# A change to a kernel

A Trainium2 kernel in raw Bass. Each change is traced through the code before it is run; then its result is given, and at the end why.

## The inputs

From the reference program:

~~~python
D_MODEL = 1024
BATCH = 1
SEQ = 256
DEPTH = 2
CHUNK = 64
Q_BLOCK = 128
HEAD_DIM = 64
A_HEADS = 8
A_KV_HEADS = 2
A_WINDOW = 128
A_WINDOW_CHUNKS = A_WINDOW // CHUNK
B_HEADS = 8
FORGET_BIAS_INIT = 2.0
C_HEADS = D_MODEL // (2 * HEAD_DIM)
A_Q = A_HEADS * HEAD_DIM
A_KV = A_KV_HEADS * HEAD_DIM
B_W = B_HEADS * HEAD_DIM
EVEN_IN = A_Q + 2 * A_KV + 3 * B_W + B_HEADS
EVEN_MIX = A_Q + B_W
C_QK = 2 * C_HEADS * HEAD_DIM
C_V = C_HEADS * 2 * HEAD_DIM
ODD_IN = 2 * C_QK + C_V
D_FF = 2816
N_EXPERTS = 8
TOP_K = 2
D_FF_EXPERT = 3584
MOE_BLOCK = 256
N_EVEN = (DEPTH + 1) // 2
N_ODD = DEPTH // 2
ALPHA = (2.0 * DEPTH) ** 0.25
BETA = (8.0 * DEPTH) ** -0.25
LN_EPS = 1e-5
RMS_EPS = 1e-5
NEG_INF = -1e30
kernel_name = "hybrid_swa_fox_diffattn_moe_deepnorm"
_drawn_inputs = setup_inputs
def setup_inputs(seed: int = 0) -> dict:
    key = jax.random.key(seed)
    ks = iter(jax.random.split(key, 32))
    def nrm(shape, scale):
        return scale * jax.random.normal(next(ks), shape, jnp.float32)
    D = D_MODEL
    return {
        "x": nrm((BATCH, SEQ, D), 1.0),
        "e_w_in": nrm((N_EVEN, D, EVEN_IN), D ** -0.5),
        "e_b_forget": FORGET_BIAS_INIT + nrm((N_EVEN, B_HEADS), 0.1),
        "e_sinks": nrm((N_EVEN, A_HEADS), 0.5),
        "e_w_out": nrm((N_EVEN, EVEN_MIX, D), BETA * EVEN_MIX ** -0.5),
        "e_ln1_g": 1.0 + nrm((N_EVEN, D), 0.02),
        "e_ln1_b": nrm((N_EVEN, D), 0.02),
        "e_w_gate": nrm((N_EVEN, D, D_FF), D ** -0.5),
        "e_w_up": nrm((N_EVEN, D, D_FF), D ** -0.5),
        "e_w_down": nrm((N_EVEN, D_FF, D), BETA * D_FF ** -0.5),
        "e_ln2_g": 1.0 + nrm((N_EVEN, D), 0.02),
        "e_ln2_b": nrm((N_EVEN, D), 0.02),
        "o_w_in": nrm((N_ODD, D, ODD_IN), D ** -0.5),
        "o_lambda_q1": nrm((N_ODD, HEAD_DIM), 0.1),
        "o_lambda_k1": nrm((N_ODD, HEAD_DIM), 0.1),
        "o_lambda_q2": nrm((N_ODD, HEAD_DIM), 0.1),
        "o_lambda_k2": nrm((N_ODD, HEAD_DIM), 0.1),
        "o_subln_g": 1.0 + nrm((N_ODD, 2 * HEAD_DIM), 0.02),
        "o_w_out": nrm((N_ODD, C_V, D), BETA * C_V ** -0.5),
        "o_ln1_g": 1.0 + nrm((N_ODD, D), 0.02),
        "o_ln1_b": nrm((N_ODD, D), 0.02),
        "o_w_router": nrm((N_ODD, D, N_EXPERTS), D ** -0.5),
        "o_w_gate": nrm((N_ODD, N_EXPERTS, D, D_FF_EXPERT), D ** -0.5),
        "o_w_up": nrm((N_ODD, N_EXPERTS, D, D_FF_EXPERT), D ** -0.5),
        "o_w_down": nrm((N_ODD, N_EXPERTS, D_FF_EXPERT, D), BETA * D_FF_EXPERT ** -0.5),
        "o_ln2_g": 1.0 + nrm((N_ODD, D), 0.02),
        "o_ln2_b": nrm((N_ODD, D), 0.02),
    }
def setup_inputs(seed=0):
    import zlib
    import numpy as np
    out = dict(_drawn_inputs(seed))
    spreads = {}
    factors = {'e_b_forget': 64.0,
     'e_sinks': 8.0,
     'o_lambda_q1': 3.264,
     'o_lambda_k1': 5.007,
     'o_lambda_q2': 3.233,
     'o_lambda_k2': 4.407,
     'o_subln_g': 7.521,
     'o_ln2_g': 7.793,
     'o_ln2_b': 7.844}
    for name, (base, spread) in spreads.items():
        noise = np.random.default_rng([zlib.crc32(name.encode()), seed]).standard_normal(out[name].shape)
        drawn = base * np.exp(spread * noise) if base else spread * noise
        out[name] = __import__('jax').numpy.asarray(drawn.astype(out[name].dtype))
    for name, factor in factors.items():
        out[name] = (out[name] * factor).astype(out[name].dtype)
    return out
~~~

## The kernel

This version passes the check below. Parts that the changes do not touch are left out, as marked.

~~~python
from contextlib import ExitStack
import numpy as np
import concourse.bass as bass
from concourse import mybir
ALU = mybir.AluOpType
ACT = mybir.ActivationFunctionType
AX_X = mybir.AxisListType.X
F32 = mybir.dt.float32
F32R = mybir.dt.float32r
I32 = mybir.dt.int32
P = 128
D = 1024
TOK = 256
TB = TOK // P
# ... lines 15 to 21 left out
D_FFE = 3584
# ... lines 23 to 28 left out
EC = D_FFE // 512
# ... lines 30 to 35 left out
PER_EXP = 6 * EC
SPLIT_AHEAD = 3
N_MOE = N_EXP * PER_EXP
# ... lines 39 to 41 left out
assert N_DENSE % DENSE_SLOTS == 0 and PER_EXP % SLOTS == 0
assert N_DENSE % SPLIT_AHEAD == 0 and PER_EXP % SPLIT_AHEAD == 0
FFN_ORDER = []
for _c in range(FC):
    FFN_ORDER += [("gate", _c), ("up", _c)] + ([("down", _c - 1)] if _c else [])
FFN_ORDER.append(("down", FC - 1))
# ... lines 48 to 56 stand in the diff
GROUPS = [("A", 0, 0), ("A", 1, 0), ("B", 0, 0), ("B", 1, 0),
          ("C", 0, 0), ("C", 1, 0), ("C", 0, 1), ("C", 1, 1)]
TR_BEFORE = [0]
for _kind, _qblk, _map in GROUPS:
    TR_BEFORE.append(TR_BEFORE[-1] + (2 * (_qblk + 1) if _kind != "C" or _map == 1 else 0))
# ... lines 62 to 64 left out
def hidden_after(what, c):
    if what == "up" and c in (0, FC - 1):
        return c
    if what == "down" and c + 1 < FC - 1:
# ... lines 69 to 74 left out
        return k % DENSE_SLOTS, k // DENSE_SLOTS + 1
    return moe_slot(k - N_DENSE)
def moe_slot(m):
    s = (m + DENSE_SLOTS) % SLOTS
# ... lines 79 to 85 stand in the diff
    with ExitStack() as ctx:
        def sb(name, shape, dt=F32):
            return ctx.enter_context(nc.sbuf_tensor(name, shape, dt))
        def sem(name):
            return ctx.enter_context(nc.semaphore(name))
# ... lines 91 to 94 left out
        acc = sb("acc", [P, TB, D])
        xt = sb("xt", [P, KT, 2, TOK], F32R)
        xth, xtl = xt[:, :, 0, :], xt[:, :, 1, :]
        hth = sb("hth", [P, 512], F32R)
        htl = sb("htl", [P, 512], F32R)
        htmp = sb("htmp", [P, 512])
# ... lines 101 to 103 left out
        ohot_t = sb("ohot_t", [P, TOK], F32R)
# ... lines 105 to 123 left out
        cum_rows = nc.dram_tensor("cum_rows", (8, TOK), F32, kind="Internal").ap()
# ... lines 125 to 129 left out
        x_rows = nc.dram_tensor("x_rows", (TOK, D), F32, kind="Internal").ap()
        extra = raw[:, DENSE_SLOTS * UNIT:]
        qa = extra[:, 0:1024].rearrange("p (b t) -> p b t", t=TOK)
        ka = extra[:, 1024:1536].rearrange("p (b t) -> p b t", t=TOK)
        qb = extra[:, 1536:2560].rearrange("p (b t) -> p b t", t=TOK)
        kb = extra[:, 2560:3584].rearrange("p (b t) -> p b t", t=TOK)
        ve = extra[:, 3584:4864].rearrange("p (t n) -> p t n", t=TB)
        fz = extra[:, 5376:5520].rearrange("p (i n) -> p i n", n=16)
        qo = extra[:, 0:2048].rearrange("p (b t) -> p b t", t=TOK)
        ko = extra[:, 2048:4096].rearrange("p (b t) -> p b t", t=TOK)
        vo = extra[:, 4096:6144].rearrange("p (t n) -> p t n", t=TB)
        S = [extra[:, 6144 + 2048 * i:8192 + 2048 * i].rearrange("p (h n) -> p h n", h=8) for i in range(2)]
        spare = biasb[:, :, :].rearrange("p h n -> p (h n)")
        xg = spare[:, 2048:3072]
# ... lines 144 to 146 left out
        def hidden(c):
            if c < FC - 1:
                return [t[:, :].rearrange("p (k n) -> p k n", k=2) for t in (hth, htl)]
            return xth[:, 0:2, :], xtl[:, 0:2, :]
        cum_t = biasb[0:8, 0, 0:TOK]
# ... lines 152 to 155 left out
        gate_sum = htmp[:, :].rearrange("p (k n) -> p k n", k=2)
        up_sum = work[:, 256:768].rearrange("p (k n) -> p k n", k=2)
        picked = [spare[:, D * i:D * i + D] for i in range(3)] + [y]
        xo = raw[:, (LAST_SLOT + 1) * UNIT:(LAST_SLOT + 2) * UNIT].rearrange("p (t n) -> p t n", t=TB)
        bias = work[:, 0:B_END]
        xt_plain = [spare[:, 2048 - D * tb:3072 - D * tb].rearrange("p (k n) -> p k n", k=KT) for tb in range(TB)]
        lam_in = extra[:, 5520:5712].rearrange("p (i n) -> p i n", n=DH)
        lam_in2 = biasb[:, 0, 0:DH]
        ohot = work[:, 1024:1280].rearrange("p (t s) -> p t s", t=TB)
# ... lines 165 to 177 stand in the diff
            return ps[5 + nn][:, :].rearrange("p (k n) -> p k n", k=4)
        rt = [spare[:, 16 * i:16 * i + 16].rearrange("p (t n) -> p t n", t=TB) for i in range(16)]
        r1 = [spare[:, 256 + 2 * i:258 + 2 * i] for i in range(9)]
        ident = con[:, C_ID:C_ID + 128]
# ... lines 182 to 185 left out
        ps = [ctx.enter_context(nc.psum_tensor(f"ps{i}", [P, 512], F32)) for i in range(8)]
# ... lines 187 to 257 left out
        g0_ps = sem("first_gather_parts_in_psum")
        g0_hi = sem("first_gather_parts_hi_ready")
        flag_rdy = sem("flag_ready")
        m_silu = sem("expert_silu")
        m_h = sem("expert_hidden")
# ... lines 263 to 268 stand in the diff
        pick_in = sem("picked_rows_in")
        zeros_rdy = sem("zeros_ready")
        slots_zero = sem("x_slots_zeroed")
        x_to_rdy = sem("x_slot_rows_known")
        x_put = sem("x_put_to_slots")
# ... lines 274 to 328 left out
        def _(sp):
# ... lines 330 to 334 left out
            sp.dma_start(x[:, 1, :], x_in[0, P:TOK, :]).then_inc(x_here[1], 16)
# ... lines 336 to 354 left out
            with sp.Fori(0, N_EXP - 1) as e:
                for j in range(PER_EXP):
# ... lines 357 to 359 left out
                    sp.wait_ge(lo_rdy, e * PER_EXP + (N_DENSE + j + 1))
                    load(w_moe[e * PER_EXP + (SLOTS + j)], moe_slot(SLOTS + j)[0])
            for m in range(SLOTS + (N_EXP - 1) * PER_EXP, N_MOE):
                if m == SLOTS + (N_EXP - 1) * PER_EXP + 4:
# ... lines 364 to 375 left out
            with sp.If(more > 0):
# ... lines 377 to 379 left out
                with sp.Fori(N_EXP, 2 * N_EXP - 1) as e:
                    for j in range(PER_EXP):
                        sp.wait_ge(lo_rdy, e * PER_EXP + (N_DENSE + j + 1))
                        load(w_moe[(e - N_EXP) * PER_EXP + (SLOTS + j)], moe_slot(SLOTS + j)[0])
                for m in range(SLOTS + (N_EXP - 1) * PER_EXP, N_PASS1):
# ... lines 385 to 391 left out
        def _(pool):
            pool.wait_ge(q0_hi, 1)
            pool.tensor_tensor(wlo[:, 0, 0:UNIT // 4], raw[:, 0:UNIT // 4], whi[:, 0, 0:UNIT // 4].bitcast(F32),
                               ALU.subtract).then_inc(q0_lo, 1)
# ... lines 396 to 416 left out
            def gather_rows(n):
                pool.wait_ge(ix_rdy, n - (N_EXP - 1))
                pool.wait_ge(ga_ps, n)
                pool.indirect_dma_start(out=xg, out_offset=None, in_=x_rows[:, :],
                                        in_offset=bass.IndirectOffsetOnAxis(ap=slot_tok[:, 0:1], axis=0),
                                        bounds_check=TOK - 1, oob_is_err=False).then_inc(ga_in, 16)
# ... lines 423 to 425 left out
            for tb in range(TB):
                pool.wait_ge(src_rdy, 7 + tb)
                pool.tensor_copy(acc[:, tb, :].rearrange("p (q k r) -> p q k r", q=4, k=KT),
# ... lines 429 to 431 left out
            for i in range(2 * TB):
                pool.indirect_dma_start(out=x_slots[:, :],
                                        out_offset=bass.IndirectOffsetOnAxis(ap=x_to[:, i:i + 1], axis=0),
                                        in_=acc[:, i // 2, :], in_offset=None,
                                        bounds_check=N_EXP * P - 1, oob_is_err=False).then_inc(x_put, 16)
            pool.wait_ge(x_put, 16 * 2 * TB)
            for n in range(1, N_EXP):
                pool.wait_ge(ga_ps, n)
                for q in range(4):
# ... lines 441 to 446 stand in the diff
            for i in range(2 * TB):
                pool.indirect_dma_start(out=picked[i], out_offset=None, in_=y_rows[:, :],
                                        in_offset=bass.IndirectOffsetOnAxis(ap=pick_row[:, i:i + 1], axis=0),
                                        bounds_check=N_EXP * P - 1, oob_is_err=False).then_inc(pick_in, 16)
# ... lines 451 to 463 left out
        def _(pe):
# ... lines 465 to 472 left out
            def turn(t, tiles=range(4), wait=True):
                src = acc if t in (1, 4) else x
# ... lines 475 to 498 left out
            def to_rows(k, bank, t=None, blocks=range(2)):
                h, l = as_cols(whi, k), as_cols(wlo, k)
                for b in blocks:
                    for kt in range(KT):
# ... lines 503 to 505 left out
                        r = three(ps[bank][:, b * TOK:(b + 1) * TOK], h[:, kt, c], l[:, kt, c],
                                  xth[:, kt, :], xtl[:, kt, :], kt == 0, kt == KT - 1)
                return r
            def to_rows_wide(k, bank, t=None):
                h, l = as_cols(whi, k), as_cols(wlo, k)
                for b in range(2):
                    for kt in range(KT):
# ... lines 513 to 516 left out
                        r = mm(ps[bank + b][:, 0:TOK], l[:, kt, c], xth[:, kt, :], start=False, stop=kt == KT - 1)
# ... lines 518 to 530 left out
            def to_cols(k, bank, n, blocks=range(TB)):
                h, l = as_cols(whi, k), as_cols(wlo, k)
                for tb in blocks:
                    for kt in range(KT):
# ... lines 535 to 539 left out
                        r = three(ps[bank][:, tb * 256:tb * 256 + n], xth[:, kt, t], xtl[:, kt, t],
                                  h[:, kt, 0:n], l[:, kt, 0:n], kt == 0, kt == KT - 1)
                return r
            def to_halves(k, second, seen, i):
                h, l = as_half(whi, k), as_half(wlo, k)
                for tb in range(TB):
# ... lines 546 to 548 left out
                    for n in range(4):
                        kt = 4 * second + n
                        r = three(ps[4 + tb][:, :], xth[:, kt, t], xtl[:, kt, t], h[:, n, :], l[:, n, :],
# ... lines 552 to 603 left out
            def cumulate():
# ... lines 605 to 608 left out
                o = ps[7][0:8, 0:TOK]
                mm(o[:, 0:P], logf[:, 0, :], tri, start=True, stop=True)
                mm(o[:, P:TOK], logf[:, 0, :], ones, start=True, stop=False)
                mm(o[:, P:TOK], logf[:, 1, :], tri, start=False, stop=True).then_inc(cum_ps, 1)
# ... lines 613 to 713 left out
            def down(c, tb, k):
# ... lines 715 to 727 left out
            for i, (what, c) in enumerate(FFN_ORDER):
# ... lines 729 to 742 left out
                else:
                    if c:
                        pe.wait_ge(f_gate if what == "gate" else f_up, c)
# ... lines 746 to 822 left out
            def scatter(n, tb):
# ... lines 824 to 826 left out
                for nn in range(2):
# ... lines 828 to 831 left out
                    mm(bank[:, :], ohot_t[:, tb * P:(tb + 1) * P], out_half(xth, nn), start=True, stop=False)
                    mm(bank[:, :], ohot_t[:, tb * P:(tb + 1) * P], out_half(xtl, nn),
                       start=False, stop=True).then_inc(sc_ps, 1)
            def scatter_last(n, nn):
# ... lines 836 to 843 left out
                for tb in range(TB):
                    mm(ps[TAIL_BANKS[2 * nn + tb]][:, :], ohot_t[:, tb * P:(tb + 1) * P], out_half(xth, nn),
# ... lines 846 to 848 left out
                for tb in range(TB):
                    mm(ps[TAIL_BANKS[2 * nn + tb]][:, :], ohot_t[:, tb * P:(tb + 1) * P], out_half(xtl, nn),
                       start=False, stop=True).then_inc(tail_ps, 1)
            def expert(e, last=False, again=False):
                def hidden_t(c):
                    pe.wait_ge(m_h, e * EC + (c + 1))
                    if c == 0 and again:
                        pe.wait_ge(sc_acc, e * 4 - (4 * N_EXP - 4))
                    for i in range(4):
                        r = pe.transpose(ps[4][:, i * P:(i + 1) * P], htmp[:, i * P:(i + 1) * P], ident)
                    r.then_inc(m_tr, 1)
                def down(c, half, j, r2, n):
                    hh, hl = expert_hidden(c, 2 * half + r2)
                    cc = slice(n * 512, n * 512 + 512)
                    return three(ps[5 + n][:, :], hh, hl, as_rows(whi, j)[:, r2, cc], as_rows(wlo, j)[:, r2, cc],
                                 c == 0 and half == 0 and r2 == 0, c == EC - 1 and half == 1 and r2 == 1)
                for j, (what, c, half) in enumerate(EXP_ORDER):
# ... lines 866 to 870 left out
                    pe.wait_ge(lo_rdy, e * PER_EXP + (N_DENSE + j + 1))
                    if what == "down":
                        if half == 0:
                            pe.wait_ge(m_lo, e * EC + (c + 1))
                        if c == 0 and half == 0:
                            pe.wait_ge(ye_rdy, e * 2 + 1)
                        if last and j == PER_EXP - 2:
                            for r2 in range(2):
                                r = down(c, 0, j, r2, 0)
                        elif last and j == PER_EXP - 1:
                            for r2 in range(2):
                                r = down(c, 1, j, r2, 0)
                            r.then_inc(y_half, 1)
                            for r2 in range(2):
                                r = down(c, 0, j - 1, r2, 1)
                            scatter_last(N_EXP, 0)
                            for r2 in range(2):
                                r = down(c, 1, j, r2, 1)
                        else:
                            for i in range(4):
                                r = down(c, half, j, i // 2, i % 2)
                    else:
                        bank = ps[(0 if what == "gate" else 2) + c % 2]
                        h, l = as_half(whi, j), as_half(wlo, j)
                        for i in range(4):
                            kt = 4 * half + i
                            r = three(bank[:, :], xth[:, kt, 0:P], xtl[:, kt, 0:P], h[:, i, :], l[:, i, :],
                                      kt == 0, kt == KT - 1)
                    r.then_inc(w_used, 1)
                    if j == 1 and again:
                        scatter(e, 0)
                    if j == 3 and again:
                        scatter(e, 1)
                    if j == 5 and (last or again):
                        if again:
                            pe.wait_ge(sc_acc, e * 4 - (4 * N_EXP - 3))
                        else:
                            pe.wait_ge(oh_rdy, 2)
                        for tb in range(TB):
                            r = pe.transpose(ps[7][:, tb * P:(tb + 1) * P], ohot[:, tb, :], ident)
                        r.then_inc(oht_ps, 1)
# ... lines 912 to 920 stand in the diff
            first_gather()
            with pe.Fori(0, N_EXP - 1) as e:
                expert(e)
            expert(N_EXP - 1, True)
# ... lines 925 to 927 left out
            with pe.If(more > 0):
# ... lines 929 to 931 left out
                with pe.Fori(N_EXP, 2 * N_EXP) as e:
                    expert(e, again=True)
# ... lines 934 to 938 left out
        def _(act):
            A = act.activation
            def hi(wait, used, j, slot):
# ... lines 942 to 944 left out
                A(unit(whi, j), raw[:, slot * UNIT:(slot + 1) * UNIT], ACT.Copy).then_inc(hi_rdy, 1)
# ... lines 946 to 951 left out
            def turned(t, tiles=range(4)):
                for i in tiles:
                    tb, half, bank = tile_of(t, i)
                    act.wait_ge(xt_ps, 4 * t + i + 1)
                    A(xt_plain[tb][:, 4 * half:4 * half + 4, :] if t == 5 else
                      xth[:, 4 * half:4 * half + 4, tb * P:(tb + 1) * P],
                      ps[bank][:, :].rearrange("p (k n) -> p k n", k=4), ACT.Copy,
# ... lines 959 to 966 left out
            def norm_root(n, tb):
                st = stats[:, tb, :]
                act.wait_ge(mean_rdy, 2 * n + tb + 1)
                link(A(spare[:, 1024:2048], acc[:, tb, :], ACT.Square, bias=st[:, 3:4], accum_out=st[:, 4:5]))
# ... lines 971 to 991 left out
            def probs_out(g):
# ... lines 993 to 997 left out
                for half in range(2):
                    for kt in range(GROUPS[g][1] + 1):
# ... lines 1000 to 1002 left out
                        A(PT[g][:, kt, half * 512:(half + 1) * 512], ps[prob_banks(g)[n % 2]][:, :],
                          ACT.Copy).then_inc(pt_ev, 1)
# ... lines 1005 to 1019 left out
            def evac_values(o, i, pair):
                for tb in range(TB):
# ... lines 1022 to 1025 left out
                    A(o[:, tb, :], ps[4 + tb][:, :], ACT.Copy).then_inc(in_ev, 1)
            def evac_even(i):
# ... lines 1028 to 1033 left out
                if i == 0:
                    A(ve[:, :, 0:A_KV], b[:, :, 0:A_KV], ACT.Copy)
                    r = A(fz[:, 0, :].rearrange("p (t n) -> p t n", t=TB), b[:, :, A_KV:A_KV + 8], ACT.Copy)
                elif i < 3:
                    for s in range(2):
                        blk = 2 * (i - 1) + s
                        r = A(qa[:, blk, :], b[:, s, :], ACT.Copy, scale=con[:, C_QS + blk:C_QS + blk + 1])
                elif i == 3:
                    A(ka[:, 0, :], b[:, 0, :], ACT.Copy)
                    A(ka[0:64, 1, :], b[64:128, 0, :], ACT.Copy)
                    r = A(ka[64:128, 1, :], b[0:64, 0, :], ACT.Copy)
                elif i < 6:
                    r = A(qb[:, 2 * (i - 4):2 * (i - 4) + 2, :], b, ACT.Copy, scale=DH ** -0.5)
                else:
                    r = A(kb[:, 2 * (i - 6):2 * (i - 6) + 2, :], b, ACT.Copy)
                r.then_inc(in_ev, 1)
            def evac_odd(i):
# ... lines 1051 to 1058 left out
                if i % 4 < 2:
                    for s in range(2):
                        r = A(qo[:, blk + s, :], b[:, s, :], ACT.Copy,
                              scale=con[:, C_QS + (blk + s) % 4:C_QS + (blk + s) % 4 + 1])
                else:
                    r = A(ko[:, blk:blk + 2, :], b, ACT.Copy)
# ... lines 1065 to 1067 left out
            A(lam[:, 0:1], con[:, 0:1], ACT.Copy)
            act.wait_ge(first_in, 16)
            A(whi[:, 0, 0:UNIT // 4], raw[:, 0:UNIT // 4], ACT.Copy).then_inc(q0_hi, 1)
            turned(0, (0,))
            A(whi[:, 0, UNIT // 4:UNIT // 2], raw[:, UNIT // 4:UNIT // 2], ACT.Copy).then_inc(q1_hi, 1)
            turned(0, (1,))
            act.wait_ge(loaded[0], 16)
            A(whi[:, 0, UNIT // 2:UNIT], raw[:, UNIT // 2:UNIT], ACT.Copy).then_inc(hi_rdy, 1)
            turned(0, (2, 3))
            act.wait_ge(second_in, 16)
            A(whi[:, 1, 0:UNIT // 2], raw[:, UNIT:UNIT + UNIT // 2], ACT.Copy).then_inc(second_hi, 1)
            act.wait_ge(loaded[1], 16)
            A(whi[:, 1, UNIT // 2:UNIT], raw[:, UNIT + UNIT // 2:2 * UNIT], ACT.Copy).then_inc(hi_rdy, 1)
            split(2)
            act.wait_ge(table_in, 16)
            for k in range(N_DENSE):
# ... lines 1084 to 1089 left out
                if K_FFN <= k < K_IN_O:
                    what, c = FFN_ORDER[k - K_FFN]
                    if what == "gate":
# ... lines 1093 to 1095 left out
                        for b in range(2):
                            A(gate_sum[:, b, :], ps[b][:, TOK:], ACT.Copy).then_inc(f_part, 1)
                        act.wait_ge(f_gate, c + 1)
                        A(htmp[:, :], htmp[:, :], ACT.Silu).then_inc(f_silu, 1)
                    if what == "up":
# ... lines 1101 to 1103 left out
                        for b in range(2):
                            A(up_sum[:, b, :], ps[2 + b][:, TOK:], ACT.Copy).then_inc(f_part, 1)
                    n = hidden_after(what, c)
                    if n is not None:
# ... lines 1108 to 1111 left out
                        A(hidden(n)[0], gate_sum, ACT.Copy).then_inc(f_hi, 1)
# ... lines 1113 to 1116 left out
                if k == 3:
                    act.wait_ge(cum_ps, 2)
                    A(cum_t, ps[7][0:8, 0:TOK], ACT.Copy).then_inc(cum_rdy, 1)
# ... lines 1120 to 1137 left out
                if k == K_OUT_O - 1:
                    for tb in range(TB):
                        if tb == 1:
                            act.wait_ge(o_ps, VALUE_ORDER.index(7) + 1)
                            for h, o in enumerate(heads_in_psum(1)):
                                r = A(spare[:, (8 + h) * P:(9 + h) * P], o, ACT.Square, accum_out=var[:, 1, h:h + 1])
# ... lines 1144 to 1147 left out
                        for h in range(4, 8):
                            r = A(acc[:, tb, h * P:(h + 1) * P], heads_in_psum(tb)[h], ACT.Copy,
# ... lines 1150 to 1153 left out
            act.wait_ge(top_v, 1)
            A(r1[3], r1[2], ACT.Exp).then_inc(top_s, 1)
            def gathered(n):
                for q in range(2):
# ... lines 1158 to 1175 stand in the diff
                            act.wait_ge(y_half, 1)
                            A(out_half(xth, 0), out_bank(0), ACT.Copy).then_inc(ye_rdy, 1)
                        act.wait_ge(w_used, e * PER_EXP + (N_DENSE + j + 1))
                        if not (last or again):
                            act.wait_ge(y_out, e * 16 + 16)
                        for nn in range(1 if last else 0, 2):
                            A(out_half(xth, nn) if last or again else y[:, nn * 512:(nn + 1) * 512].rearrange(
                                "p (k n) -> p k n", k=4), out_bank(nn), ACT.Copy).then_inc(ye_rdy, 1)
                    if j == 6 and last:
                        A(acc[:, :, :], x[:, :, :], ACT.Copy, scale=ALPHA).then_inc(acc_rdy, 1)
                    if j < PER_EXP - 3 or not last:
                        hi(e * (16 * (PER_EXP // SLOTS)) + 16 * n, e * PER_EXP + (N_DENSE + j + 1), j, s)
                    if j == 6 and (last or again):
# ... lines 1189 to 1197 stand in the diff
                        A(stats[:, 1, 5:6], eps[:, 0:1], ACT.Sqrt)
            for q in range(4):
                if q < 3:
                    act.wait_ge(g0_ps, q + 1)
                else:
                    act.wait_ge(ga_ps, 1)
                r = A(xth[:, 2 * q:2 * q + 2, 0:P], part_bank(q)[:, 0:2 * P].rearrange("p (k n) -> p k n", k=2), ACT.Copy)
# ... lines 1205 to 1207 left out
            A(stats[:, 1, 5:6], eps[:, 0:1], ACT.Silu)
# ... lines 1209 to 1214 left out
            with act.If(more > 0):
# ... lines 1216 to 1218 left out
                A(stats[:, 1, 5:6], eps[:, 0:1], ACT.Silu)
                gathered(N_EXP)
                with act.Fori(N_EXP, 2 * N_EXP) as e:
                    expert(e, again=True)
# ... lines 1223 to 1228 left out
        def _(dve):
# ... lines 1230 to 1234 left out
            def lo(count, j, slot):
                dve.wait_ge(hi_rdy, count)
                dve.tensor_tensor(unit(wlo, j), raw[:, slot * UNIT:(slot + 1) * UNIT],
                                  unit(whi, j).bitcast(F32), ALU.subtract).then_inc(lo_rdy, 1)
# ... lines 1239 to 1243 left out
            def turned(t, tiles=range(4)):
                for i in tiles:
# ... lines 1246 to 1249 left out
                    if t == 4:
                        dve.scalar_tensor_tensor(out=xtl[part], in0=plain, scalar=sub_g[:, 0:1],
                                                 in1=xth[part].bitcast(F32), op0=ALU.mult,
                                                 op1=ALU.subtract).then_inc(xtl_rdy, 1)
                    else:
                        dve.tensor_tensor(xtl[part], plain, xth[part].bitcast(F32), ALU.subtract).then_inc(xtl_rdy, 1)
            def score_max(g):
# ... lines 1257 to 1263 left out
                for i, h in enumerate(SCORE_ORDER):
                    dve.wait_ge(s_ps, 4 * g + i // 2 + 1)
                    bank, c0 = score_at(h)
                    dve.tensor_tensor_reduce(
# ... lines 1268 to 1271 left out
                        op0=ALU.subtract if kind == "B" else ALU.add, op1=ALU.max,
# ... lines 1273 to 1280 left out
            def head_out(g):
# ... lines 1282 to 1289 left out
                o = acc[:, qblk, (0 if kind == "A" else 512):(512 if kind == "A" else 1024)]
# ... lines 1291 to 1308 left out
            def head_norm(qblk):
                if qblk == 0:
                    for half, bank in enumerate(OUT_BANKS[6]):
                        if half == 0:
                            dve.wait_ge(o_left, 1)
                        else:
                            dve.wait_ge(o_ps, VALUE_ORDER.index(6) + 1)
                        link(dve.tensor_copy(spare[:, half * 512:(half + 1) * 512], ps[bank][:, :]))
                        for h in range(4 * half, 4 * half + 4):
                            r = dve.tensor_tensor_reduce(out=spare[:, (16 + h) * P:(17 + h) * P], in0=heads_in_psum(0)[h],
                                                         in1=spare[:, h * P:(h + 1) * P], scale=1.0, scalar=0.0,
# ... lines 1320 to 1324 left out
            def head_norm_end(qblk):
# ... lines 1326 to 1329 left out
                dve.tensor_tensor(acc[:, qblk, 0:512].rearrange("p (h n) -> p h n", h=4),
# ... lines 1331 to 1389 left out
            dve.memset(htmp[:, 0:P], 0.0).then_inc(zeroed, 1)
# ... lines 1391 to 1408 left out
            for k in range(N_DENSE):
# ... lines 1410 to 1415 left out
                if K_FFN <= k < K_IN_O:
                    what, c = FFN_ORDER[k - K_FFN]
                    if what != "down":
                        n0, o, done = (0, gate_sum, f_gate) if what == "gate" else (2, up_sum, f_up)
                        for b in range(2):
                            dve.wait_ge(f_part, 4 * c + n0 + b + 1)
                            r = dve.tensor_tensor(o[:, b, :], ps[n0 + b][:, 0:TOK], o[:, b, :], ALU.add)
                        r.then_inc(done, 1)
                    if what == "up":
# ... lines 1425 to 1428 left out
                    if n is not None:
                        h, l = hidden(n)
                        dve.wait_ge(f_hi, n + 1)
                        dve.tensor_tensor(l, gate_sum, h.bitcast(F32), ALU.subtract).then_inc(f_lo, 1)
# ... lines 1433 to 1436 left out
                if k == 5:
                    dve.wait_ge(cum_in, 16)
                    for h in range(8):
                        for b in range(TB):
                            c = slice(P * b, P * b + P * (b + 1))
                            r = dve.scalar_tensor_tensor(
                                out=biasb[:, h, c], in0=cum_all[:, h, 0:P * (b + 1)],
                                scalar=cumtok[:, b, h:h + 1], in1=bias[:, B_B + P * b:B_B + P * b + P * (b + 1)],
                                op0=ALU.subtract, op1=ALU.subtract)
                    r.then_inc(bb_rdy, 1)
                    dve.wait_ge(bb_rdy, 1)
                if k == 0:
                    dve.wait_ge(small_in, 5 * 16)
                    link(dve.tensor_scalar(snk[:, 1, :], snk[:, 0, :], -1.0, None, ALU.mult))
                    link(dve.tensor_tensor_reduce(out=htmp[:, 0:DH], in0=lam_in[:, 0, :], in1=lam_in[:, 1, :], scale=1.0,
                                                  scalar=0.0, op0=ALU.mult, op1=ALU.add, accum_out=lam[:, 0:1]))
                    dve.tensor_tensor_reduce(out=htmp[:, DH:2 * DH], in0=lam_in[:, 2, :], in1=lam_in2, scale=1.0,
# ... lines 1454 to 1460 left out
                if k == 1:
                    dve.wait_ge(lam_s, 1)
                    link(dve.tensor_tensor(lam[:, 2:3], lam[:, 1:2], lam[:, 0:1], ALU.subtract))
# ... lines 1464 to 1469 left out
                    link(dve.tensor_tensor(fz[:, 5, :], fz[:, 2, :], fz[:, 5, :], ALU.subtract))
# ... lines 1471 to 1474 left out
                if k == 1:
# ... lines 1476 to 1479 left out
                    dve.tensor_tensor(logf[:, :, :], fz[:, 8, :].rearrange("p (t n) -> p t n", t=TB),
                                      fz[:, 7, :].rearrange("p (t n) -> p t n", t=TB), ALU.subtract).then_inc(fg_v, 1)
# ... lines 1482 to 1495 left out
            def second_unit_lo(part):
# ... lines 1497 to 1499 left out
                return dve.tensor_tensor(unit(wlo, j)[:, c], raw[:, s * UNIT:(s + 1) * UNIT][:, c],
                                         unit(whi, j)[:, c].bitcast(F32), ALU.subtract)
# ... lines 1502 to 1521 left out
            dve.tensor_tensor(r1[2], lg2[:, :, 1], lg2[:, :, 0], ALU.subtract).then_inc(top_v, 1)
# ... lines 1523 to 1528 left out
            def slot_rows():
# ... lines 1530 to 1532 left out
                link(dve.tensor_tensor(oh2, chosen, oh1, ALU.subtract))
# ... lines 1534 to 1538 left out
            def expert_out_lo(n, last):
                for nn in range(2):
                    dve.wait_ge(ye_rdy, 2 * n + (nn + 2))
                    r = dve.tensor_tensor(out_half(xtl, nn), out_bank(nn), out_half(xth, nn).bitcast(F32), ALU.subtract)
                    if nn == 1:
                        r.then_inc(yl_rdy, 1)
                    elif last:
# ... lines 1546 to 1551 left out
            def gathered(n):
                dve.wait_ge(ga_hi, n + 1)
                for q in range(2):
                    part = (slice(None), slice(4 * q, 4 * q + 4), slice(0, P))
                    r = dve.tensor_tensor(xtl[part], ps[1 + 2 * q][:, :].rearrange("p (k n) -> p k n", k=4),
                                          xth[part].bitcast(F32), ALU.subtract)
                    r.then_inc(ga_left if q == 0 else ga_lo, 1)
            def rows_turned(n, half):
                if half == 0:
                    dve.wait_ge(ga_in, n * 64)
                else:
                    dve.wait_ge(m_h, n * EC - 1)
# ... lines 1564 to 1567 left out
            def scattered(n, tb):
                for nn in range(2):
                    i = 2 * tb + nn
                    o = acc[:, tb, nn * 512:(nn + 1) * 512]
# ... lines 1572 to 1574 left out
                                             op0=ALU.mult, op1=ALU.add).then_inc(sc_acc, 1)
            def scattered_last(n, nn):
                for tb in range(TB):
                    o = acc[:, tb, nn * 512:(nn + 1) * 512]
                    dve.wait_ge(tail_ps, 4 * (n // N_EXP - 1) + 2 * nn + tb + 1)
# ... lines 1580 to 1590 stand in the diff
            def picked_sum(i):
                if i == 0:
                    dve.wait_ge(pick_in, 16 * 2 * TB)
                o = acc[:, i // 2, :]
                link(dve.scalar_tensor_tensor(out=o, in0=picked[i], scalar=pick_gate[:, i:i + 1], in1=o,
                                              op0=ALU.mult, op1=ALU.add))
            def expert(e, last=False, again=False):
                for j, (what, c, half) in enumerate(EXP_ORDER):
                    if last and j in ROWS_AT:
                        gates_and_rows(ROWS_AT.index(j))
                    if last and j in PICK_AT:
                        picked_sum(PICK_AT.index(j))
                    if j == 1 and again:
                        scattered(e, 0)
# ... lines 1605 to 1619 stand in the diff
                        one_hot(e, e)
                    if j == 6 and again:
                        dve.wait_ge(oht_ps, e - (N_EXP - 2))
                        one_hot(e + 1, e + 1)
# ... lines 1624 to 1630 stand in the diff
            for q in range(4):
                if q < 3:
                    dve.wait_ge(g0_hi, q + 1)
                else:
                    dve.wait_ge(ga_hi, 1)
                part = (slice(None), slice(2 * q, 2 * q + 2), slice(0, P))
                r = dve.tensor_tensor(xtl[part], part_bank(q)[:, 0:2 * P].rearrange("p (k n) -> p k n", k=2),
                                      xth[part].bitcast(F32), ALU.subtract)
# ... lines 1639 to 1679 left out
            def last_norm(n):
# ... lines 1681 to 1684 left out
                for tb in range(TB):
                    dve.wait_ge(mean_rdy, 2 * n + tb + 1)
                    r = dve.scalar_tensor_tensor(out=xo[:, tb, :], in0=acc[:, tb, :], scalar=stats[:, tb, 3:4],
# ... lines 1688 to 1702 left out
            with dve.If(more > 0):
# ... lines 1704 to 1711 left out
                with dve.Fori(N_EXP, 2 * N_EXP) as e:
                    expert(e, again=True)
# ... lines 1714 to 1718 left out
def constants():
# ... lines 1720 to 1729 left out
    c[:, C_TOK:C_TOK + TB] = np.arange(TOK).reshape(TB, P).T
    t, s = np.arange(TOK)[:, None], np.arange(TOK)[None, :]
# ... lines 1732 to 1734 left out
    for at, valid in ok.items():
        full = np.where(valid, 0.0 if at == B_B else near, -1e30 if at == B_B else -1e34)
        b[:, at:at + P] = full[0:P, 0:P]
        b[:, at + P:at + BIAS_W] = full[P:TOK, :]
# ... lines 1739 to 1748 left out
def dense_stream(e_w_in, e_w_out, e_w_gate, e_w_up, e_w_down, o_w_in, o_w_out):
# ... lines 1750 to 1756 left out
    gate, up, down = col_units(e_w_gate), col_units(e_w_up), row_units(e_w_down)
    part = {"gate": gate, "up": up, "down": down}
# ... lines 1759 to 1762 left out
def expert_stream(w_gate, w_up, w_down):
    out = np.empty((N_MOE + SPLIT_AHEAD, P, UNIT), w_gate.dtype)
    for e in range(N_EXP):
        for j, (what, c, half) in enumerate(EXP_ORDER):
            if what == "down":
                r = c * 512 + half * 256
                u = w_down[e, r:r + 256].reshape(2, P, D)
            else:
                w = w_gate if what == "gate" else w_up
                u = w[e, half * 512:half * 512 + 512, c * 512:(c + 1) * 512].reshape(4, P, 512)
            out[e * PER_EXP + j] = u.transpose(1, 0, 2).reshape(P, UNIT)
# ... lines 1774 to 1803 left out
~~~

## The check

Each version is built for the chip and then run in the instruction-level simulator with its race detector on. The run must end, and the outputs must be finite and agree with the reference within bounds. A version can fail by a data race, a semaphore race, a deadlock, NaN or inf, wrong values, a read of memory that it has not written, or a refusal by the build. The simulator fills memory that was never written with NaN and refuses most reads of bytes that still belong to an earlier tile.

## Change 1, to the kernel above

~~~diff
--- before.py
+++ after.py
@@ -48,9 +48,15 @@
 EXP_ORDER = []
 for _c in range(EC):
     EXP_ORDER += [("gate", _c, 0), ("gate", _c, 1), ("up", _c, 0), ("up", _c, 1)]
-    if _c:
-        EXP_ORDER += [("down", _c - 1, 0), ("down", _c - 1, 1)]
-EXP_ORDER += [("down", EC - 1, 0), ("down", EC - 1, 1)]
+    if _c > 1:
+        EXP_ORDER += [("down", _c - 2, 0), ("down", _c - 2, 1)]
+for _c in (EC - 2, EC - 1):
+    EXP_ORDER += [("down", _c, 0), ("down", _c, 1)]
+MOVED = EC - 1
+UP_END = [EXP_ORDER.index(("up", _c, 1)) for _c in range(EC)]
+MOVE_AT = {UP_END[_c] + 1: _c for _c in range(MOVED)}
+SQUARES_AT = {UP_END[_c] + 5: _c for _c in range(MOVED)}
+HIDDEN_AT = {UP_END[_c] + 6: _c for _c in range(MOVED)}
 C_ID, C_TRI, C_QS, C_IOTA, C_REV, C_TOK, C_ROW, C_END = 0, 128, 384, 388, 516, 524, 526, 534
 BIAS_W = 384
 B_A, B_B, B_C, B_END = 0, 384, 768, 1152
@@ -79,7 +85,7 @@
     return s, (N_DENSE // DENSE_SLOTS if s < DENSE_SLOTS else 0) + m // SLOTS + 1
 LAST_SLOT = moe_slot(N_MOE - SLOTS)[0]
 TAIL_BANKS = (7, 4, 0, 2)
-ROWS_TURN = (PER_EXP - 10, PER_EXP - 9)
+ROWS_TURN = (PER_EXP - 11, PER_EXP - 10)
 PICK_AT = (26, 29, 32, 35)
 ROWS_AT = (0, 2, 4, 6, 8, 10, 12)
 def trunk(nc, x_in, w_dense, w_moe, cst, bias_cst, vec_rows, sinks, b_forget, lam_rows, subln, w_router, out):
@@ -165,13 +171,18 @@
         def out_half(t, nn):
             return t[:, 4 - 4 * nn:8 - 4 * nn, P:TOK]
         def expert_hidden(c, f):
-            if c < EC - 1:
+            if c < EC - 1 and c % 2 == 0:
                 return hth[:, f * P:(f + 1) * P], htl[:, f * P:(f + 1) * P]
-            return xth[:, f, P:TOK], xtl[:, f, P:TOK]
+            f0 = 4 if c < EC - 1 else 0
+            return xth[:, f0 + f, P:TOK], xtl[:, f0 + f, P:TOK]
         def expert_hidden_all(c):
-            if c < EC - 1:
+            if c < EC - 1 and c % 2 == 0:
                 return [t[:, :].rearrange("p (k n) -> p k n", k=4) for t in (hth, htl)]
-            return [t[:, 0:4, P:TOK] for t in (xth, xtl)]
+            f0 = 4 if c < EC - 1 else 0
+            return [t[:, f0:f0 + 4, P:TOK] for t in (xth, xtl)]
+        h_rows = [htmp[:, :], spare[:, 512:1024]]
+        h_moved = [spare[:, 1024:1536], spare[:, 1536:2048]]
+        h_turned = [acc[:, 0, 0:512], acc[:, 0, 512:1024]]
         def part_bank(q):
             return ps[(2, 3, 6, 5)[q]]
         def out_bank(nn):
@@ -263,6 +274,7 @@
         m_tr = sem("expert_hidden_t_in_psum")
         m_hi = sem("expert_hidden_hi")
         m_lo = sem("expert_hidden_lo")
+        h_in = sem("expert_hidden_moved")
         xr_out = sem("x_rows_written")
         y_out = sem("expert_out_rows_written")
         pick_rdy = sem("picked_rows_known")
@@ -441,6 +453,11 @@
                     pool.dma_start(xg[32 * q:32 * q + 32, :].rearrange("s (u c) -> s u c", u=4),
                                    x_slots[n * P:(n + 1) * P, 256 * q:256 * q + 256].rearrange(
                                        "(u s) c -> s u c", u=4)).then_inc(ga_in, 16)
+                for c in range(MOVED):
+                    h, l = expert_hidden_all(c)
+                    pool.wait_ge(m_hi, (n - 1) * EC + c + 1)
+                    pool.tensor_tensor(l, h_turned[c % 2].rearrange("p (k n) -> p k n", k=4), h.bitcast(F32),
+                                       ALU.subtract).then_inc(m_lo, 1)
             pool.wait_ge(pick_rdy, 1)
             pool.wait_ge(y_out, 16 * N_EXP)
             pool.wait_ge(ga_ps, N_EXP)
@@ -912,9 +929,9 @@
                     if j == 8 and again:
                         pe.wait_ge(oht_rdy, e - (N_EXP - 2))
                         find_rows(e + 1)
-                    if (what, half) == ("gate", 1) and c:
+                    if (what, half) == ("gate", 1) and c and (last or again):
                         hidden_t(c - 1)
-                    if j == PER_EXP - 4:
+                    if j == PER_EXP - 5:
                         hidden_t(EC - 1)
                     if j == PER_EXP - 3 and again:
                         turn_rows(e + 1)
@@ -1158,18 +1175,28 @@
                     act.wait_ge(ga_ps, n + 1)
                     r = A(xth[:, 4 * q:4 * q + 4, 0:P], ps[1 + 2 * q][:, :].rearrange("p (k n) -> p k n", k=4), ACT.Copy)
                 r.then_inc(ga_hi, 1)
-            def gated(e, j, c):
+            def gated(e, j, c, moved):
                 act.wait_ge(w_used, e * PER_EXP + (N_DENSE + j + 1))
-                A(htmp[:, :], ps[c % 2][:, :], ACT.Silu).then_inc(m_silu, 1)
-            def hidden_hi(e, c):
+                if moved:
+                    A(h_rows[c % 2].rearrange("p (q f r) -> p f q r", q=4, f=4),
+                      ps[c % 2][:, :].rearrange("p (f q r) -> p f q r", q=4, f=4), ACT.Silu).then_inc(m_silu, 1)
+                else:
+                    A(htmp[:, :], ps[c % 2][:, :], ACT.Silu).then_inc(m_silu, 1)
+            def hidden_hi(e, c, moved=False):
                 act.wait_ge(m_tr, e * EC + (c + 1))
-                A(expert_hidden_all(c)[0], ps[4][:, :].rearrange("p (k n) -> p k n", k=4), ACT.Copy).then_inc(m_hi, 1)
+                A(expert_hidden_all(c)[0], (h_turned[c % 2] if moved else ps[4][:, :]).rearrange("p (k n) -> p k n", k=4),
+                  ACT.Copy).then_inc(m_hi, 1)
+            def hidden_move(e, c):
+                act.wait_ge(m_h, e * EC + (c + 1))
+                for q in range(4):
+                    act.dma_start(h_moved[c % 2][32 * q:32 * q + 32, :].rearrange("s (u f) -> s u f", u=4),
+                                  h_rows[c % 2][:, P * q:P * q + P].rearrange("(u s) f -> s u f", u=4)).then_inc(h_in, 16)
             def expert(e, last=False, again=False):
                 for j, (what, c, half) in enumerate(EXP_ORDER):
                     s, n = moe_slot(j + SPLIT_AHEAD)
                     if (what, half, c) == ("up", 1, EC - 1):
-                        gated(e, j, c)
-                    if j == PER_EXP - 4:
+                        gated(e, j, c, False)
+                    if j == PER_EXP - 5:
                         hidden_hi(e, EC - 1)
                     if j == PER_EXP - 1:
                         if last:
@@ -1189,9 +1216,13 @@
                         act.wait_ge(oht_ps, e - (N_EXP - 2))
                         A(ohot_t[:, :], ps[7][:, 0:256], ACT.Copy).then_inc(oht_rdy, 1)
                     if (what, half) == ("up", 1) and c < EC - 1:
-                        gated(e, j, c)
-                    if (what, half) == ("gate", 1) and c:
+                        gated(e, j, c, not (last or again))
+                    if (what, half) == ("gate", 1) and c and (last or again):
                         hidden_hi(e, c - 1)
+                    if j in MOVE_AT and not (last or again):
+                        hidden_move(e, MOVE_AT[j])
+                    if j in HIDDEN_AT and not (last or again):
+                        hidden_hi(e, HIDDEN_AT[j], True)
                     if j == PER_EXP - 3 and not last:
                         gathered(e + 1)
                     if j == PER_EXP - 3 and last:
@@ -1580,11 +1611,26 @@
                     dve.scalar_tensor_tensor(out=o, in0=ps[TAIL_BANKS[2 * nn + tb]][:, :],
                                              scalar=gates[:, tb, n:n + 1], in1=o, op0=ALU.mult, op1=ALU.add,
                                              accum_out=stats[:, tb, nn:nn + 1]).then_inc(tail_acc, 1)
-            def gated(e, c):
+            def gated(e, c, moved):
                 dve.wait_ge(m_silu, e * EC + (c + 1))
-                dve.tensor_tensor(htmp[:, :], htmp[:, :], ps[2 + c % 2][:, :], ALU.mult).then_inc(m_h, 1)
-            def hidden_lo(e, c):
+                if moved:
+                    h = h_rows[c % 2].rearrange("p (q f r) -> p f q r", q=4, f=4)
+                    dve.tensor_tensor(h, h, ps[2 + c % 2][:, :].rearrange("p (f q r) -> p f q r", q=4, f=4),
+                                      ALU.mult).then_inc(m_h, 1)
+                else:
+                    dve.tensor_tensor(htmp[:, :], htmp[:, :], ps[2 + c % 2][:, :], ALU.mult).then_inc(m_h, 1)
+            def hidden_squares(e, c):
+                dve.wait_ge(h_in, e * (64 * MOVED) + 64 * (c + 1))
+                if c == 0:
+                    dve.wait_ge(x_put, 16 * 2 * TB)
+                if c > 1:
+                    dve.wait_ge(m_lo, e * EC + (c - 1))
+                dve.transpose(h_turned[c % 2].rearrange("p (f u s) -> p f u s", f=4, u=4),
+                              h_moved[c % 2].rearrange("p (u f r) -> p f u r", f=4, u=4)).then_inc(m_tr, 1)
+            def hidden_lo(e, c, after_moved=False):
                 dve.wait_ge(m_hi, e * EC + (c + 1))
+                if after_moved:
+                    dve.wait_ge(m_lo, e * EC + MOVED)
                 h, l = expert_hidden_all(c)
                 dve.tensor_tensor(l, ps[4][:, :].rearrange("p (k n) -> p k n", k=4), h.bitcast(F32),
                                   ALU.subtract).then_inc(m_lo, 1)
@@ -1605,15 +1651,17 @@
                     if j == 3 and again:
                         scattered(e, 1)
                     if (what, half, c) == ("up", 1, EC - 1):
-                        gated(e, c)
-                    if j == PER_EXP - 4:
-                        hidden_lo(e, EC - 1)
+                        gated(e, c, False)
+                    if j == PER_EXP - 5:
+                        hidden_lo(e, EC - 1, not (last or again))
                     if j == PER_EXP - 1 and (last or again):
                         expert_out_lo(e, last)
                     if j < PER_EXP - 3 or not last:
                         lo(e * PER_EXP + (N_DENSE + j + SPLIT_AHEAD + 1), j, moe_slot(j + SPLIT_AHEAD)[0])
                     if (what, half) == ("up", 1) and c < EC - 1:
-                        gated(e, c)
+                        gated(e, c, not (last or again))
+                    if j in SQUARES_AT and not (last or again):
+                        hidden_squares(e, SQUARES_AT[j])
                     if j in ROWS_TURN and not (last or again):
                         rows_turned(e + 1, ROWS_TURN.index(j))
                     if j == 3 and last:
@@ -1624,7 +1672,7 @@
                     if j == 9 and again:
                         dve.wait_ge(ix_ps, e - (N_EXP - 2))
                         dve.tensor_copy(slot_tok[:, :], ps[7][:, 256:257]).then_inc(ix_rdy, 1)
-                    if (what, half) == ("gate", 1) and c:
+                    if (what, half) == ("gate", 1) and c and (last or again):
                         hidden_lo(e, c - 1)
                     if j == PER_EXP - 3 and not last:
                         gathered(e + 1)
~~~

### Trace

1. The hunks, in diff order.
 - `EXP_ORDER` puts downs 0 to 4 two chunks behind; `MOVED`, `UP_END`, `MOVE_AT`, `SQUARES_AT` and `HIDDEN_AT` are new.
 - `ROWS_TURN` moves one place earlier.
 - `expert_hidden` and `expert_hidden_all` put odd chunks in `xth[:, 4:8, P:TOK]`. `h_rows` (`htmp`, spare 512:1024), `h_moved` (spare 1024:2048) and `h_turned` (`acc[:, 0, :]`) are new.
 - `h_in` is a new semaphore.
 - Pool takes the low parts of six chunks and increments `m_lo`.
 - PE calls `hidden_t(c - 1)` only under `last or again`; chunk 6 moves to `PER_EXP - 5`.
 - ACT gets permuted `gated`, `hidden_hi` from `h_turned`, and `hidden_move` with four DMAs.
 - DVE gets permuted `gated`, `hidden_squares`, and `hidden_lo` with an extra wait; the call sites follow.

2. Order table. With EC = 7 and PER_EXP = 42, chunks 0 and 1 take j = 0..7, and chunk 2 takes 8..11 with down 0 at 12, 13. Then chunk 3 is 14..17 with down 1 at 18, 19; chunk 4 is 20..23 with down 2 at 24, 25; chunk 5 is 26..29 with down 3 at 30, 31; chunk 6 is 32..35 with down 4 at 36, 37. Downs 5 and 6 fill 38..41, so the count is 42. `UP_END` = 3, 7, 11, 17, 23, 29, 35. Moves are at 4, 8, 12, 18, 24, 30, squares at 8, 12, 16, 22, 28, 34, and hidden at 9, 13, 17, 23, 29, 35.

3. Does the permutation give the right square? `h_rows[p, 128q+32f+r]` holds h[p, 128f+32q+r]. The intended move puts token 32u+s of group q on partition 32q+s, at column 128u+32f+r. The 32×32 transposes give partition 32q+r, column 128f+32u+s. That is hidden row by token within block f, which is what `hidden_hi` expects. The intended algebra is right.

4. Two engines now increment `m_tr`: DVE for chunks 0..5 and PE for chunk 6. Could PE supply the sixth count? PE's `pe.wait_ge(m_h, e * EC + (c + 1))` for c = 6 needs DVE's `gated` at j = 35, after squares 5 at j = 34. The next expert's squares 0 needs PE units issued after that transpose. These counts are ordered.

5. `m_lo` comes from Pool for 0..5 and from DVE for 6. `dve.wait_ge(m_lo, e * EC + MOVED)` places DVE's increment seventh. Pool's next chunk waits for a later `m_hi`. This closes too.

6. Buffer reuse. Squares c waits `m_lo` for chunk c-2 before rewriting `h_turned[c % 2]`, and squares 0 waits `x_put` 64, so the scatters out of `acc` have ended. ACT's hi(2) write to `hth` at j = 17 follows its wait for `w_used` of unit 17, past down 0 at 12, 13. Chunk 3's write at 23 follows down 1 at 18, 19. In the last expert, chunk 5's `xth[4:8]` is read at 38, 39, before `y_half` lets ACT overwrite it. `gated(2)` rewrites `htmp` at j = 11, after `hidden_hi(0)` at j = 9, whose safety rests on the `h_in` wait taken next.

7. Does `h_in` identify a finished move? Each `hidden_move` issues four DMAs with `.then_inc(h_in, 16)`, 64 in all. DVE waits `e * (64 * MOVED) + 64 * (c + 1)`. For e = 0:
 - DVE at j = 7 runs `gated(e, 1)`, which makes `m_h` 2. Its inputs are `m_silu` 2 and PE's up unit, neither of which needs `h_in`.
 - ACT at j = 8 runs `hidden_move(e, 1)`, guarded only by `act.wait_ge(m_h, 2)`. ACT's first wait that implies move 0 has landed is `hidden_hi(0)`, `m_tr` 1, at j = 9.
 - DVE at j = 8 runs squares 0 with `wait_ge(h_in, 64)`.
 
 So move 1's four DMAs can be in flight while DVE waits for move 0's 64. Increments of either move can fill that count.

8. Does sharing the ACT queue order them? The Trainium skill's DMA page says completion is not FIFO per issuing engine. It warns that two DMAs in flight on one semaphore can let a wait pass before the earlier one has landed, and asks for one semaphore per in-flight slot. Two `h_moved` slots share `h_in`, so nothing closes the suspicion. Squares 0 may then read `h_moved[0]` before it is written.

9. Other trips. Move 2 at ACT j = 12 needs `m_h` 3 from DVE j = 11, while squares 1 is at DVE j = 12; `hidden_hi(1)` is at ACT j = 13. The same overlap stands. Move 3 at j = 18 needs `gated(3)` at DVE j = 17, after squares 2 at j = 16, so it is ordered, and moves 4 and 5 likewise. Move 0 of the next expert comes after all six. The fault belongs to chunks 0/1 and 1/2, where units are four apart rather than six.

10. The DMA's source is `h_rows[c % 2][:, P * q:P * q + P].rearrange("(u s) f -> s u f", u=4)`. It is SBUF, with a leading step of one partition and a second dim stepping 32 partitions. The DMA page lists such an SBUF-side pattern as one that builds and runs but mis-addresses, since the partition comes from dim 0 only. The row gather keeps its partition blocking on the DRAM side, in `x_slots`. Whether the simulator follows the chip here or walks the flat pattern is not shown, nor whether the builder refuses it. If it follows the chip, wrong or unwritten bytes come in.

11. Deadlock. Squares 0 needs move 0, which needs `m_h` 1 from DVE j = 3. ACT j = 9 needs squares 0, and DVE's `lo` at j = 8 needs only ACT's earlier `hi`. Pool waits `ga_ps` n, met before expert n-1 starts, then `m_hi`. `rows_turned` at 31 and 32 needs `m_h` 6 from j = 29, and its `ga_in` DMAs are issued before Pool's subtractions. No cycle appears.

12. Operands. Pool's subtraction reads `acc` and `xth`/`hth` in SBUF, never PSUM. The `gated` multiply has one PSUM input. Both are legal.

13. Weighing. The `h_in` overlap is present in the first expert on the printed waits, whatever the DMA timing, and a detector that follows ordering meets it at squares 0. The partition-stepping source is a second danger, which could show as wrong values or a refusal depending on unseen behaviour. The forecast is a semaphore race on `h_in`.

Verdict before the run: it fails with a semaphore race (chance of passing: 15 in 100).

### Result

The version was refused by the build.

~~~text
AssertionError: Cannot rearrange SBTensorHandle or PSumTensorHandle across different partitions
  line 955, in trunk: @block.scalar
  line 1241, in _: expert(e)
  line 1223, in expert: hidden_move(e, MOVE_AT[j])
  line 1193, in hidden_move: h_rows[c % 2][:, P * q:P * q + P].rearrange("(u s) f -> s u f", u=4)).then_inc(h_in, 16)
~~~

## Trying a fix

Step 10 found it: the printed `"(u s) f -> s u f"` source view of `h_rows` splits SBUF partitions, which the builder refuses. A repair must give each of the four u blocks its own DMA; that makes sixteen per move and recounts `h_in`, whose step 7 overlap goes too.

~~~diff
--- before.py
+++ after.py
@@ -275,5 +275,5 @@
         m_hi = sem("expert_hidden_hi")
         m_lo = sem("expert_hidden_lo")
-        h_in = sem("expert_hidden_moved")
+        h_in = [sem(f"expert_hidden_moved{i}") for i in range(2)]
         xr_out = sem("x_rows_written")
         y_out = sem("expert_out_rows_written")
@@ -1190,6 +1190,7 @@
                 act.wait_ge(m_h, e * EC + (c + 1))
                 for q in range(4):
-                    act.dma_start(h_moved[c % 2][32 * q:32 * q + 32, :].rearrange("s (u f) -> s u f", u=4),
-                                  h_rows[c % 2][:, P * q:P * q + P].rearrange("(u s) f -> s u f", u=4)).then_inc(h_in, 16)
+                    for u in range(4):
+                        act.dma_start(h_moved[c % 2][32 * q:32 * q + 32, P * u:P * u + P],
+                                      h_rows[c % 2][32 * u:32 * u + 32, P * q:P * q + P]).then_inc(h_in[c % 2], 16)
             def expert(e, last=False, again=False):
                 for j, (what, c, half) in enumerate(EXP_ORDER):
@@ -1621,5 +1622,5 @@
                     dve.tensor_tensor(htmp[:, :], htmp[:, :], ps[2 + c % 2][:, :], ALU.mult).then_inc(m_h, 1)
             def hidden_squares(e, c):
-                dve.wait_ge(h_in, e * (64 * MOVED) + 64 * (c + 1))
+                dve.wait_ge(h_in[c % 2], e * (128 * MOVED) + 256 * (c // 2 + 1))
                 if c == 0:
                     dve.wait_ge(x_put, 16 * 2 * TB)
~~~

Every DMA now takes 32 consecutive partitions on both sides, so no view splits them. A move adds 256 to its slot's count, three moves per expert make 768, and `hidden_hi` of chunk c comes before move c+2 on ACT, so a slot never has two moves in flight. The risks are one more semaphore, counts up to 5376, and hidden faults in the transposes or in left-out uses of `spare`. These leave a fair chance of passing. Chance of passing: 70 in 100.

The patched version passed the check.

The run confirms that the patched version builds, agrees with the reference and meets no race, in the check and not on a chip. The patch cures the refusal and keeps the move, the permutation and the delayed downs. It gives up four DMAs per move for sixteen. Splitting `h_in` by slot is proven by no run on its own, since all hunks ran together. The "must" of the try is too strong: the row gather shows another form that builds, with the blocks split on a DRAM side, which here would need a write to DRAM first.

## Why change 1 failed

The deciding rule comes from the message: a rearrange of an `SBTensorHandle` or `PSumTensorHandle`, as `h_rows` is in this raw Bass kernel, must leave the partition dim whole. The Trainium skill's DMA page gives the reason on the chip's side: the partition is taken from dim 0 only. Before the change these lines did not exist. The kernel's own row gather splits a leading dim only on the `x_slots` side, in DRAM, and takes SBUF as plain 32-partition slices.

On a chip. The build refuses this version, so no program exists and nothing reaches a chip.

The trace in hindsight. Step 10 reached the deciding line, quoted it and identified the partition step, but left it open: "nor whether the builder refuses it". Step 13 then ranked it below the semaphore, although a refusal comes before any race, so its forecast and the verdict of a semaphore race were false. The printed code gave a hint: the passing gather slices SBUF as `xg[32 * q:32 * q + 32, :]` and splits partitions nowhere. Step 10 also repeated the page's remark that such a pattern "builds and runs"; this `rearrange` does not get that far.

Steps 7 to 9 found that moves 0 and 1, and moves 1 and 2, can overlap on the single `h_in`. No run shows that race, because the refused version never ran. The patched version does not have it: each parity has its own semaphore, and move 2 is issued after ACT's `hidden_hi(0)`, which needs squares 0 and so the full count of move 0.

To carry over. When a change adds a rearrange of an SBUF or PSUM view, for a DMA or for a compute instruction, check first that it leaves the partition dim whole: splitting 128 partitions into a later dim is refused here. Take a separate partition slice for each block, or split on a DRAM side. Rank a build refusal ahead of any race.
